# Reordering of cross-engine work around attention softmax, the norms and the start of the MoE layer (routing, first gather, overflow bookkeeping)

A Trainium2 kernel in raw Bass, reviewed for correctness before it was run.

## The reference

~~~python
import jax, jax.numpy as jnp
from jax import lax
import numpy as np
D_MODEL = 1024
BATCH = 1
SEQ = 256
DEPTH = 2
HEAD_DIM = 64
N_Q_HEADS = 8
N_KV_HEADS = 2
GQA_GROUP = N_Q_HEADS // N_KV_HEADS
ATTN_WIDTH = N_Q_HEADS * HEAD_DIM
KV_WIDTH = N_KV_HEADS * HEAD_DIM
WINDOW = 128
BLOCK = 128
CONV_WIDTH = D_MODEL - ATTN_WIDTH
CONV_KERNEL = 31
IN_PROJ_WIDTH = ATTN_WIDTH + 2 * KV_WIDTH + 2 * CONV_WIDTH
D_FF_DENSE = 2816
N_EXPERTS = 8
TOP_K = 2
D_FF_EXPERT = 3584
N_DENSE = (DEPTH + 1) // 2
N_MOE = DEPTH // 2
NORM_EPS = 1e-6
kernel_name = "hybrid_swa_sink_conformer_moe"
def rms_norm(x, g):
    xf = x.astype(jnp.float32)
    y = xf * lax.rsqrt(jnp.mean(xf * xf, axis=-1, keepdims=True) + NORM_EPS)
    return (y * g.astype(jnp.float32)).astype(x.dtype)
def layer_norm(x, g, b):
    xf = x.astype(jnp.float32)
    mu = jnp.mean(xf, axis=-1, keepdims=True)
    var = jnp.mean(jnp.square(xf - mu), axis=-1, keepdims=True)
    y = (xf - mu) * lax.rsqrt(var + NORM_EPS)
    return (y * g.astype(jnp.float32) + b.astype(jnp.float32)).astype(x.dtype)
def alibi_slopes():
    h = jnp.arange(1, N_Q_HEADS + 1, dtype=jnp.float32)
    return jnp.exp2(-8.0 * h / N_Q_HEADS)
def sliding_window_attention(q, k, v, sinks):
    B, S = q.shape[0], q.shape[1]
    nb = S // BLOCK
    qb = q.reshape(B, nb, BLOCK, N_KV_HEADS, GQA_GROUP, HEAD_DIM)
    def band(t):
        t = t.reshape(B, nb, BLOCK, N_KV_HEADS, HEAD_DIM)
        prev = jnp.pad(t, ((0, 0), (1, 0), (0, 0), (0, 0), (0, 0)))[:, :-1]
        return jnp.concatenate([prev, t], axis=2)
    kb, vb = band(k), band(v)
    scores = jnp.einsum('bnqkgd,bnskd->bnkgqs', qb, kb,
                        preferred_element_type=jnp.float32) * (HEAD_DIM ** -0.5)
    dist = (jnp.arange(BLOCK)[:, None] + BLOCK) - jnp.arange(2 * BLOCK)[None, :]
    valid = (dist >= 0) & (dist < WINDOW)
    first_blk_pad = (jnp.arange(nb)[:, None, None] == 0) & (jnp.arange(2 * BLOCK) < BLOCK)[None, None, :]
    valid = valid[None] & ~first_blk_pad
    slopes = alibi_slopes().reshape(N_KV_HEADS, GQA_GROUP)
    scores = scores - slopes[:, :, None, None] * dist.astype(jnp.float32)
    scores = jnp.where(valid[None, :, None, None], scores, -jnp.inf)
    sink = jnp.broadcast_to(sinks.astype(jnp.float32).reshape(N_KV_HEADS, GQA_GROUP, 1, 1),
                            scores.shape[:-1] + (1,))
    probs = jax.nn.softmax(jnp.concatenate([scores, sink], axis=-1), axis=-1)[..., :-1]
    out = jnp.einsum('bnkgqs,bnskd->bnqkgd', probs.astype(v.dtype), vb)
    return out.reshape(B, S, ATTN_WIDTH)
def conformer_conv(u, gate, w_dw, b_dw, ln_g, ln_b):
    h = u * jax.nn.sigmoid(gate)
    hp = jnp.pad(h, ((0, 0), (CONV_KERNEL - 1, 0), (0, 0)))
    h = lax.conv_general_dilated(hp, w_dw[:, None, :].astype(h.dtype), window_strides=(1,),
                                 padding='VALID', dimension_numbers=('NWC', 'WIO', 'NWC'),
                                 feature_group_count=CONV_WIDTH) + b_dw
    h = layer_norm(h, ln_g, ln_b)
    return jax.nn.silu(h)
def dense_swiglu(h, w_gate, w_up, w_down):
    return (jax.nn.silu(h @ w_gate) * (h @ w_up)) @ w_down
def moe_swiglu(h, w_router, w_gate, w_up, w_down):
    B, S, D = h.shape
    t = h.reshape(-1, D)
    logits = (t @ w_router).astype(jnp.float32)
    top_v, top_i = lax.top_k(logits, TOP_K)
    top_w = jax.nn.softmax(top_v, axis=-1)
    combine = jnp.sum(jax.nn.one_hot(top_i, N_EXPERTS, dtype=jnp.float32) * top_w[..., None], axis=1)
    out = jnp.zeros_like(t)
    for e in range(N_EXPERTS):
        y = (jax.nn.silu(t @ w_gate[e]) * (t @ w_up[e])) @ w_down[e]
        out = out + combine[:, e:e + 1].astype(t.dtype) * y
    return out.reshape(B, S, D)
def setup_inputs(seed: int = 0) -> dict:
    key = jax.random.key(seed)
    ks = jax.random.split(key, 24)
    f32 = jnp.float32
    nrm = lambda k, shape, scale: jax.random.normal(k, shape, f32) * scale
    return {
        "x": nrm(ks[0], (BATCH, SEQ, D_MODEL), 1.0),
        "attn_norm_g": 1.0 + nrm(ks[1], (DEPTH, D_MODEL), 0.02),
        "w_in": nrm(ks[2], (DEPTH, D_MODEL, IN_PROJ_WIDTH), D_MODEL ** -0.5),
        "q_norm_g": 1.0 + nrm(ks[3], (DEPTH, HEAD_DIM), 0.02),
        "k_norm_g": 1.0 + nrm(ks[4], (DEPTH, HEAD_DIM), 0.02),
        "sinks": nrm(ks[5], (DEPTH, N_Q_HEADS), 0.5),
        "conv_w": nrm(ks[6], (DEPTH, CONV_KERNEL, CONV_WIDTH), CONV_KERNEL ** -0.5),
        "conv_b": nrm(ks[7], (DEPTH, CONV_WIDTH), 0.02),
        "conv_ln_g": 1.0 + nrm(ks[8], (DEPTH, CONV_WIDTH), 0.02),
        "conv_ln_b": nrm(ks[9], (DEPTH, CONV_WIDTH), 0.02),
        "w_out": nrm(ks[10], (DEPTH, D_MODEL, D_MODEL), D_MODEL ** -0.5),
        "ffn_norm_g": 1.0 + nrm(ks[11], (DEPTH, D_MODEL), 0.02),
        "dense_w_gate": nrm(ks[12], (N_DENSE, D_MODEL, D_FF_DENSE), D_MODEL ** -0.5),
        "dense_w_up": nrm(ks[13], (N_DENSE, D_MODEL, D_FF_DENSE), D_MODEL ** -0.5),
        "dense_w_down": nrm(ks[14], (N_DENSE, D_FF_DENSE, D_MODEL), D_FF_DENSE ** -0.5),
        "w_router": nrm(ks[15], (N_MOE, D_MODEL, N_EXPERTS), D_MODEL ** -0.5),
        "moe_w_gate": nrm(ks[16], (N_MOE, N_EXPERTS, D_MODEL, D_FF_EXPERT), D_MODEL ** -0.5),
        "moe_w_up": nrm(ks[17], (N_MOE, N_EXPERTS, D_MODEL, D_FF_EXPERT), D_MODEL ** -0.5),
        "moe_w_down": nrm(ks[18], (N_MOE, N_EXPERTS, D_FF_EXPERT, D_MODEL), D_FF_EXPERT ** -0.5),
    }
def reference(x, attn_norm_g, w_in, q_norm_g, k_norm_g, sinks, conv_w, conv_b, conv_ln_g,
              conv_ln_b, w_out, ffn_norm_g, dense_w_gate, dense_w_up, dense_w_down,
              w_router, moe_w_gate, moe_w_up, moe_w_down):
    B, S, _ = x.shape
    o_k = ATTN_WIDTH
    o_v = o_k + KV_WIDTH
    o_c = o_v + KV_WIDTH
    o_g = o_c + CONV_WIDTH
    for layer in range(DEPTH):
        h = rms_norm(x, attn_norm_g[layer])
        proj = h @ w_in[layer]
        q = proj[..., :o_k].reshape(B, S, N_Q_HEADS, HEAD_DIM)
        k = proj[..., o_k:o_v].reshape(B, S, N_KV_HEADS, HEAD_DIM)
        v = proj[..., o_v:o_c].reshape(B, S, N_KV_HEADS, HEAD_DIM)
        q = rms_norm(q, q_norm_g[layer])
        k = rms_norm(k, k_norm_g[layer])
        attn_out = sliding_window_attention(q, k, v, sinks[layer])
        conv_out = conformer_conv(proj[..., o_c:o_g], proj[..., o_g:], conv_w[layer],
                                  conv_b[layer], conv_ln_g[layer], conv_ln_b[layer])
        x = x + jnp.concatenate([attn_out, conv_out], axis=-1) @ w_out[layer]
        h = rms_norm(x, ffn_norm_g[layer])
        if layer % 2 == 0:
            i = layer // 2
            x = x + dense_swiglu(h, dense_w_gate[i], dense_w_up[i], dense_w_down[i])
        else:
            i = layer // 2
            x = x + moe_swiglu(h, w_router[i], moe_w_gate[i], moe_w_up[i], moe_w_down[i])
    return x
_drawn_inputs = setup_inputs
def setup_inputs(seed=0):
    import zlib
    import numpy as np
    out = dict(_drawn_inputs(seed))
    spreads = {}
    factors = {'q_norm_g': 3.058, 'k_norm_g': 5.324, 'sinks': 2.879}
    for name, (base, spread) in spreads.items():
        noise = np.random.default_rng([zlib.crc32(name.encode()), seed]).standard_normal(out[name].shape)
        drawn = base * np.exp(spread * noise) if base else spread * noise
        out[name] = __import__('jax').numpy.asarray(drawn.astype(out[name].dtype))
    for name, factor in factors.items():
        out[name] = (out[name] * factor).astype(out[name].dtype)
    return out
~~~

## The kernel before

This version passed the check below.

Parts that the change does not touch are left out, as marked.

~~~python
from contextlib import ExitStack
import concourse.bass as bass
from concourse import mybir
F32 = mybir.dt.float32
F32R = mybir.dt.float32r
I32 = mybir.dt.int32
ALU = mybir.AluOpType
ACT = mybir.ActivationFunctionType
AX = mybir.AxisListType
P = 128
WINDOW = 128
RAW_RING = 6
PART_RING = 3
SLOT = 2048
TERMS = ((0, 0), (0, 1), (1, 0))
def hybrid_trunk(nc, x, attn_norm_g, w_in, q_norm_g, k_norm_g, sinks, conv_w, conv_b, conv_ln_g,
                 conv_ln_b, w_out, ffn_norm_g, dense_w_gate, dense_w_up, dense_w_down,
                 w_router, moe_w_gate, moe_w_up, moe_w_down, out):
    _, S, D = x.shape
    L, _, IN_W = w_in.shape
    HD = q_norm_g.shape[1]
    NH = sinks.shape[1]
    TAPS, CW = conv_w.shape[1], conv_w.shape[2]
    AW = NH * HD
    KVW = (IN_W - AW - 2 * CW) // 2
    NKV = KVW // HD
    DFF = dense_w_gate.shape[2]
    NE, EFF = moe_w_gate.shape[1], moe_w_gate.shape[3]
    NB = S // P
    KC = D // P
    CC = CW // P
    HP = NH // 2
    PAD = TAPS - 1
    EPS = 1e-6
    NPRM = TAPS + 3
    assert NB == 2 and KC == 8 and CC == 4 and HD == 64 and NKV == 2 and NH == 8 and L == 2
    FRONT_SLOTS = 11
    DG = DFF // 256
    EG = EFF // 512
    S_FRONT = [0, FRONT_SLOTS + 3 * DG]
    S_DENSE = FRONT_SLOTS
    S_MOE = S_FRONT[1] + FRONT_SLOTS
    PAIR = 6 * 2 * EG
    S_OVER = S_MOE + NE * EG * 6
    OVER = 6 * EG
    def at(i, per, const):
        return const if i is None else i * per + const
    with ExitStack() as ctx:
        def sb(name, shape, dt=F32):
            return ctx.enter_context(nc.sbuf_tensor(name, shape, dt))
        def sem(name):
            return ctx.enter_context(nc.semaphore(name))
# ... lines 53 to 109 left out
        ps = ctx.enter_context(nc.psum_tensor("ps", [P, 8, 512], F32))
        MAX_OVER = (2 * S) // (P + 1)
        y_dram = nc.dram_tensor("y_slots", ((NE + MAX_OVER) * P, D), F32, kind="Internal").ap()
        zero_r = sb("zero_r", [P, P], F32R)
        CONST_LOADS = 16 * 11
        DVE_CONSTS = 5
        GATHER_AT = 3
# ... lines 117 to 129 left out
        HEAD_COLS = L * CC * NPRM
# ... lines 131 to 228 left out
        VAL, GATE = AW + 2 * KVW, AW + 2 * KVW + CW
        def passes_in_all(eng):
            eng.wait_ge(over_ready, 1)
            return eng.value_load(before_i[0:1, NE:NE + 1], min_val=0, max_val=MAX_OVER)
        def overflow_passes(eng, n_passes, one_pass):
            with eng.If(n_passes > 0):
                with eng.Fori(0, NE) as e:
# ... lines 236 to 248 left out
        def _(sp):
# ... lines 250 to 268 left out
            def dense_down(s, row, i=None):
                load(s, dd_v[:, bass.ds(row, 2), :], 2, i, 6)
            def gate_up(s, e, g, i, per):
                for n, v in enumerate((eg_v, eu_v)):
                    for j in range(2):
# ... lines 274 to 286 left out
            def constants():
                sp.dma_start(prm[0:TAPS, :, :], conv_w.rearrange("l k c -> k l c")).then_inc(consts_loaded, 16)
                for r, v in enumerate((conv_b, conv_ln_g, conv_ln_b)):
                    sp.dma_start(prm[TAPS + r:TAPS + r + 1, :, :], v.rearrange("(o l) c -> o l c", o=1)).then_inc(consts_loaded, 16)
                for r in range(2):
                    for n, g in enumerate((q_norm_g, k_norm_g)):
# ... lines 293 to 321 left out
        def _(pool):
# ... lines 323 to 327 left out
            pool.memset(tri[:, :], 1.0).then_inc(pool_consts, 1)
            pool.memset(tri8[:, :, :], 1.0).then_inc(pool_consts, 1)
            pool.iota(iota_c[:, :].bitcast(I32), pattern=[[1, P]], base=0, channel_multiplier=0).then_inc(pool_consts, 1)
            pool.iota(base_ei[:, :], pattern=[[P, NE]], base=0, channel_multiplier=0).then_inc(pool_consts, 1)
            pool.iota(ndist[:, :].bitcast(I32), pattern=[[1, 2 * P]], base=-P, channel_multiplier=-1).then_inc(pool_consts, 1)
# ... lines 333 to 335 left out
            pool.affine_select(out=tri8[:, :, :], in_=tri8[:, :, :], compare_op=ALU.is_ge, fill=0.0, base=-1,
                               pattern=[[1, NE], [-1, NE]], channel_multiplier=0).then_inc(pool_consts, 1)
            pool.tensor_copy(iota_c[:, :], iota_c[:, :].bitcast(I32)).then_inc(pool_consts, 1)
            pool.tensor_copy(base_e[:, :], base_ei[:, :]).then_inc(pool_consts, 1)
            pool.tensor_copy(ndist[:, :], ndist[:, :].bitcast(I32)).then_inc(pool_consts, 1)
# ... lines 341 to 346 left out
            def conv(l):
                for tap in range(1, TAPS):
                    n = TAPS * l + tap
                    pool.wait_ge(product_done, 2 * (n + 1))
                    if tap > 1:
                        pool.wait_ge(conv_pool, n - 1 - l)
                    pool.tensor_tensor(cacc[:, 2:4, :], cacc[:, 2:4, :], products[tap % 4], ALU.add).then_inc(conv_pool, 1)
                pool.wait_ge(conv_pool, (TAPS - 1) * (l + 1))
                pool.dma_start(gnorm[:, 1, :], ffn_norm_g[l].partition_broadcast(P)).then_inc(gain_loaded[1], 16)
            conv(0)
# ... lines 357 to 372 left out
            pool.wait_ge(rows_ready, 1)
            pool.wait_ge(w_low_done, n_passes * OVER + S_OVER)
            pool.sem_inc(passes_ended, 1)
            for r in range(2):
# ... lines 377 to 381 left out
        def _(act):
            def high(s, i=None, per=0):
# ... lines 384 to 386 left out
                act.activation(w_part[0][:, s % PART_RING, :], raw[:, s % RAW_RING, :], ACT.Copy).then_inc(w_high_done, 1)
            def norm(q, slots, split=True):
                for b in range(NB):
                    if q == 0:
# ... lines 391 to 396 left out
                for j in range(KC // 2):
# ... lines 398 to 403 left out
                    else:
                        act.activation(hT_plain[:, 2 * j:2 * j + 2, :], src, ACT.Copy).then_inc(hT_plain_done, 1)
            def multiply(l, first, end):
                for tap in range(first, end):
                    if tap > 4:
                        act.wait_ge(conv_pool, (TAPS - 1) * l + tap - 4)
                    for c in range(2, CC):
                        w = pcol[:, l, c, tap:tap + 1]
                        src = hpad[:, c, tap:tap + S]
                        if tap == 0:
                            act.activation(cacc[:, c, :], src, ACT.Identity, scale=w, bias=pcol[:, l, c, TAPS:TAPS + 1]).then_inc(product_done, 1)
                        else:
                            act.activation(products[tap % 4][:, c - 2, :], src, ACT.Copy, scale=w).then_inc(product_done, 1)
            def load_table(function):
                act.activation(warm[:, 0:1], eps_t[:, :], function)
            def front(l):
# ... lines 420 to 439 left out
                act.activation(q_sq, ps[:, 0:2, :], ACT.Square).then_inc(qk_sq_done, 1)
                multiply(l, 5, 8)
                load_table(ACT.Sqrt)
                act.wait_ge(w_used, b + 7)
                kv = ps[:, 2, :].rearrange("p (b n) -> p b n", b=NB)
                act.activation(k_sq, kv[:, :, 0:KVW], ACT.Square).then_inc(qk_sq_done, 1)
                act.wait_ge(qk_ss_done, 2 * l + 2)
                act.activation(qkr[:, :], qkss[:, :], ACT.Sqrt, scale=1.0 / HD, bias=eps_t[:, :]).then_inc(qk_rms_done, 1)
                multiply(l, 8, 10)
                multiply(l, 10, 11)
                act.wait_ge(qk_turned, 2 * l + 1)
                act.activation(kT[:, :, :], ps[:, 3, :].rearrange("p (g t) -> p g t", g=NKV), ACT.Copy, scale=qkg[:, 1, l:l + 1]).then_inc(qkT_done, 1)
                act.activation(v_sb[:, :, :], kv[:, :, KVW:2 * KVW], ACT.Copy).then_inc(v_done, 1)
                multiply(l, 11, 12)
                act.wait_ge(qk_turned, 2 * l + 2)
                act.activation(qT[:, :, :], ps[:, 4:6, :].rearrange("p a (j t) -> p (a j) t", j=2), ACT.Copy, scale=qkg[:, 0, l:l + 1]).then_inc(qkT_done, 1)
                multiply(l, 12, 16)
                high(b + 8)
                multiply(l, 16, 21)
                high(b + 9)
                multiply(l, 21, 23)
                for t in range(NB):
                    if t:
                        multiply(l, 23, 27)
                    act.wait_ge(max_done, NB * l + t + 1)
                    for h in range(NH):
                        act.activation(scores[t][:, h, :], scores[t][:, h, :], ACT.Exp, bias=mx[:, t, h:h + 1],
                                       accum_out=psums[:, t, h:h + 1]).then_inc(exp_done, 1)
                multiply(l, 27, TAPS)
                for m in range(3):
                    act.wait_ge(p_turned, 3 * l + m + 1)
                    bank = (4, 0, 2)[m]
                    act.activation(pT[:, m, :, :], ps[:, bank:bank + 2, :].rearrange("p a (h q) -> p (a h) q", h=4), ACT.Copy).then_inc(pT_done, 1)
                for t in range(NB):
                    act.wait_ge(pv_done, NB * l + t + 1)
                    act.activation(cat[0][:, 0:HP, t * P:(t + 1) * P], ps[:, 6 + t, :].rearrange("p (j q) -> p j q", j=HP), ACT.Copy).then_inc(cat_high_done, 1)
                load_table(ACT.Sqrt)
                act.wait_ge(ln_step, 2 * l + 1)
                act.activation(ln_sq, cacc[:, :, :], ACT.Square).then_inc(ln_sq_done, 1)
                act.wait_ge(ln_sum, 2 * l + 2)
                act.activation(ln_sd, ps[:, 1, 0:S], ACT.Sqrt, bias=eps_t[:, :]).then_inc(ln_sd_done, 1)
                high(b + 10)
                load_table(ACT.Silu)
                act.wait_ge(ln_step, 2 * l + 2)
                for c in range(CC):
                    act.activation(cacc[:, c, :], cacc[:, c, :], ACT.Silu, scale=pcol[:, l, c, TAPS + 1:TAPS + 2],
                                   bias=pcol[:, l, c, TAPS + 2:TAPS + 3]).then_inc(silu_c, 1)
                    if c % 2:
                        act.wait_ge(silu_c, CC * l + c + 1)
# ... lines 489 to 494 left out
            def expert_steps(s, n, e, experts, following, i, pers):
                per_s, per_n, per_e = pers
                for k in range(experts * EG):
# ... lines 498 to 513 left out
                    if k % EG == EG - 1:
                        x_ = e + k // EG
                        act.wait_ge(w_used, at(i, per_s, t + (2 if last else 6)))
                        act.wait_ge(y_free, at(i, per_e, x_ + 1))
                        act.activation(y_sb, ps[:, 4:6, :].rearrange("p a n -> p (a n)"), ACT.Copy).then_inc(y_copied, 1)
# ... lines 519 to 538 left out
                    act.wait_ge(prod_done, at(i, 2, u + 2))
                    act.activation(act_part[0][:, 1 - u, :], prod_t, ACT.Copy).then_inc(act_high_done, 1)
                    high(t + 5, i, 6)
            front(1)
            for j in range(2):
                high(S_MOE + j)
            norm(3, (S_MOE + 2,), split=False)
            act.wait_ge(zdiff_done, 1)
            act.activation(zt[:, :], zt[:, :], ACT.Exp).then_inc(z_done, 1)
            n_passes = passes_in_all(act)
            gather_high(None, 0, 0)
            high(S_MOE + 3)
            act.wait_ge(w_used, S_MOE + 2)
            act.activation(silu_t, ps[:, 0, :], ACT.Silu).then_inc(silu_done, 1)
            high(S_MOE + 4)
            high(S_MOE + 5)
            with act.Fori(0, NE // 2 - 1) as i:
                expert_steps(S_MOE + 4, 0, 0, 2, True, i, (PAIR, 2 * EG, 2))
            expert_steps(S_MOE + 4 + (NE // 2 - 1) * PAIR, (NE - 2) * EG, NE - 2, 2, False, None, (0, 0, 0))
            def one_pass(e, m):
                for j in range(3):
                    high(S_OVER + j, m, OVER)
# ... lines 561 to 565 left out
                high(S_OVER + 5, m, OVER)
                expert_steps(S_OVER + 4, NE * EG, NE, 1, False, m, (OVER, EG, 1))
            overflow_passes(act, n_passes, one_pass)
        @block.vector
        def _(dve):
            steps = [0]
            def link(ins):
                steps[0] += 1
                ins.then_inc(dve_step, 1)
                dve.wait_ge(dve_step, steps[0])
            def low(s, i=None, per=0):
                dve.wait_ge(w_high_done, at(i, per, s + 1))
                r, q = s % RAW_RING, s % PART_RING
                dve.tensor_tensor(w_part[1][:, q, :], raw[:, r, :], w_part[0][:, q, :], ALU.subtract).then_inc(w_low_done, 1)
            def norm(q, slots, split=True):
                for b in range(NB):
                    if q > 0:
                        if b == 0:
                            dve.wait_ge(block0_projected, q)
                        else:
                            dve.wait_ge(w_used, (S_DENSE, S_FRONT[1], S_MOE)[q - 1])
                        dve.tensor_tensor(xr[:, b, :], xr[:, b, :], ps[:, 4 + 2 * b:6 + 2 * b, :].rearrange("p a n -> p (a n)"), ALU.add).then_inc(x_added, 1)
                    dve.wait_ge(rms_done, 2 * q + b + 1)
                    link(dve.reciprocal(rstd[:, q, b:b + 1], rms[:, q, b:b + 1]))
                    dve.wait_ge(gain_loaded[q % 2], 16 * (q // 2 + 1))
                    dve.scalar_tensor_tensor(out=h_td[:, b, :], in0=xr[:, b, :], scalar=rstd[:, q, b:b + 1],
                                             in1=gnorm[:, q % 2, :], op0=ALU.mult, op1=ALU.mult).then_inc(h_done, 1)
                for slot in (() if split else slots):
                    low(slot)
                if split:
                    for j in range(KC // 2):
                        if j % 2 == 0 and j // 2 < len(slots):
                            low(slots[j // 2])
                        dve.wait_ge(hT_high_done, 4 * q + j + 1)
                        dve.tensor_tensor(hT[1][:, 2 * j:2 * j + 2, :], ps[:, j, :].rearrange("p (k t) -> p k t", k=2),
                                          hT[0][:, 2 * j:2 * j + 2, :], ALU.subtract).then_inc(hT_low_done, 1)
            def conv(l, first, end):
                for tap in range(first, end):
                    for c in range(2):
                        n = 2 * (TAPS * l + tap) + c
                        w = pcol[:, l, c, tap:tap + 1]
                        src = hpad[:, c, tap:tap + S]
                        if tap == 0:
                            dve.tensor_scalar(cacc[:, c, :], src, w, pcol[:, l, c, TAPS:TAPS + 1],
                                              ALU.mult, ALU.add).then_inc(conv_dve, 1)
                        else:
                            dve.wait_ge(conv_dve, n - 1)
                            dve.scalar_tensor_tensor(out=cacc[:, c, :], in0=src, scalar=w, in1=cacc[:, c, :],
                                                     op0=ALU.mult, op1=ALU.add).then_inc(conv_dve, 1)
            def bias_and_max(l, t):
                n = P * (t + 1)
                dve.wait_ge(pool_consts, 12)
                dve.wait_ge(scored, NB * l + t + 1)
                banks = ps[:, 0:4, :] if t else ps[:, 6:8, :]
                raw_s = banks.rearrange("p a (h s) -> p (a h) s", s=n)
                for h in range(NH):
                    dve.scalar_tensor_tensor(out=scores[t][:, h, 0:n], in0=ndist[:, 2 * P - n:2 * P], scalar=2.0 ** (-8.0 * (h + 1) / NH),
                                             in1=raw_s[:, head_place(h), :], op0=ALU.mult, op1=ALU.add).then_inc(biased, 1)
                dve.tensor_copy(scores[t][:, :, n], sink_b[:, l, :]).then_inc(biased, 1)
                dve.wait_ge(biased, (NH + 1) * (NB * l + t + 1))
                link(dve.tensor_reduce(mx[:, t, :], scores[t], AX.X, ALU.max))
                dve.tensor_scalar(mx[:, t, :], mx[:, t, :], -1.0, None, ALU.mult).then_inc(max_done, 1)
            def normalise(l, t):
                n = P * (t + 1)
                dve.wait_ge(exp_done, NH * (NB * l + t + 1))
                link(dve.reciprocal(pinv[:, t, :], psums[:, t, :]))
                dve.tensor_tensor(scores[t][:, :, 0:n], scores[t][:, :, 0:n],
                                  pinv[:, t, :].unsqueeze(2).to_broadcast([P, NH, n]), ALU.mult).then_inc(probs_done, 1)
            def front(l):
                b = S_FRONT[l]
# ... lines 636 to 642 left out
                dve.wait_ge(sig_done, l + 1)
                dve.tensor_tensor(hpad[:, :, PAD:PAD + S], ps[:, 4:6, :].rearrange("p a (c t) -> p (a c) t", c=2), sig, ALU.mult).then_inc(glu_done, 1)
                dve.wait_ge(glu_done, l + 1)
                low(b + 6)
                if l == 0:
                    dve.wait_ge(prm_turned, 1)
                    dve.tensor_copy(pcol[:, :, :, :].rearrange("p l c n -> p (l c n)"), ps[:, 3, 0:HEAD_COLS]).then_inc(prm_ready, 1)
                    dve.tensor_scalar(qkg[:, 0, :], ps[:, 3, HEAD_COLS:HEAD_COLS + L], HD ** -0.5, None, ALU.mult).then_inc(prm_ready, 1)
                    dve.tensor_copy(qkg[:, 1, :], ps[:, 3, HEAD_COLS + L:HEAD_COLS + 2 * L]).then_inc(prm_ready, 1)
                    dve.wait_ge(prm_ready, 3)
# ... lines 653 to 655 left out
                dve.wait_ge(qk_sq_done, 2 * l + 1)
                dve.tensor_reduce(qkss[:, 0:NB * NH], q_sq.rearrange("p b (h d) -> p (b h) d", d=HD), AX.X, ALU.add).then_inc(qk_ss_done, 1)
                conv(l, 5, 7)
                dve.wait_ge(qk_sq_done, 2 * l + 2)
                dve.tensor_reduce(qkss[:, NB * NH:], k_sq.rearrange("p b (h d) -> p (b h) d", d=HD), AX.X, ALU.add).then_inc(qk_ss_done, 1)
                dve.wait_ge(qk_rms_done, l + 1)
                link(dve.reciprocal(qkr[:, :], qkr[:, :]))
                kr = qkr[:, NB * NH:].rearrange("p (b g) -> p b g", b=NB).unsqueeze(3).to_broadcast([P, NB, NKV, HD])
                k_ps = ps[:, 2, :].rearrange("p (b m d) -> p b m d", b=NB, d=HD)[:, :, 0:NKV, :]
                for r in range(2):
                    dve.tensor_tensor(kdup[:, :, :, r, :], k_ps, kr, ALU.mult).then_inc(qk_ready, 1)
                q3 = q_n.rearrange("p b (h d) -> p (b h) d", d=HD)
                dve.tensor_tensor(q3, ps[:, 0:2, :].rearrange("p b (h d) -> p (b h) d", d=HD),
                                  qkr[:, 0:NB * NH].unsqueeze(2).to_broadcast([P, NB * NH, HD]), ALU.mult).then_inc(qk_ready, 1)
                conv(l, 7, 13)
                low(b + 7)
                conv(l, 13, 16)
                bias_and_max(l, 0)
                conv(l, 16, 20)
                bias_and_max(l, 1)
                normalise(l, 0)
                conv(l, 20, 24)
                normalise(l, 1)
                conv(l, 24, TAPS)
                for t in range(NB):
                    dve.wait_ge(cat_high_done, 4 * l + t + 1)
                    dve.tensor_tensor(cat[1][:, 0:HP, t * P:(t + 1) * P], ps[:, 6 + t, :].rearrange("p (j q) -> p j q", j=HP),
                                      cat[0][:, 0:HP, t * P:(t + 1) * P], ALU.subtract).then_inc(cat_low_done, 1)
                low(b + 8)
                dve.wait_ge(ln_sum, 2 * l + 1)
                dve.tensor_tensor(cacc[:, :, :], cacc[:, :, :], ps[:, 0, 0:S].unsqueeze(1).to_broadcast([P, CC, S]), ALU.subtract).then_inc(ln_step, 1)
                low(b + 9)
                dve.wait_ge(ln_sd_done, l + 1)
                link(dve.reciprocal(ln_r, ln_sd))
                dve.tensor_tensor(cacc[:, :, :], cacc[:, :, :], ln_r.unsqueeze(1).to_broadcast([P, CC, S]), ALU.mult).then_inc(ln_step, 1)
                low(b + 10)
                for c in range(0, CC, 2):
                    dve.wait_ge(cat_high_done, 4 * l + 3 + c // 2)
                    dve.tensor_tensor(cat[1][:, CC + c:CC + c + 2, :], cacc[:, c:c + 2, :], cat[0][:, CC + c:CC + c + 2, :], ALU.subtract).then_inc(cat_low_done, 1)
            def route():
                dve.wait_ge(routed, 1)
                link(dve.tensor_copy(lg[:, :, :], ps[:, 4, 0:NB * NE].rearrange("p (b e) -> p b e", b=NB)))
                for b in range(NB):
                    mine = lg[:, b, :].unsqueeze(2).to_broadcast([P, NE, NE])
                    other = lg[:, b, :].unsqueeze(1).to_broadcast([P, NE, NE])
                    link(dve.tensor_tensor(cmp_a[:, b], other, mine, ALU.is_gt))
                    link(dve.tensor_tensor(cmp_b[:, b], other, mine, ALU.is_equal))
                    link(dve.tensor_tensor(cmp_b[:, b], cmp_b[:, b], tri8[:, :, :], ALU.mult))
                    link(dve.tensor_tensor(cmp_a[:, b], cmp_a[:, b], cmp_b[:, b], ALU.add))
                link(dve.tensor_reduce(rank[:, :, :], cmp_a[:, :, :, :], AX.X, ALU.add))
                for r in range(2):
                    link(dve.tensor_scalar(selr[:, r], rank[:, :, :], float(r), None, ALU.is_equal))
                dve.tensor_tensor(sel[:, :, :], selr[:, 0], selr[:, 1], ALU.add).then_inc(sel_done, 1)
                for r in range(2):
                    link(dve.tensor_tensor(tmp8[:, r], selr[:, r], lg[:, :, :], ALU.mult))
                link(dve.tensor_reduce(top_l[:, :, :], tmp8[:, :, :, :], AX.X, ALU.add))
                dve.tensor_tensor(zt[:, :], top_l[:, 1], top_l[:, 0], ALU.subtract).then_inc(zdiff_done, 1)
                dve.wait_ge(counted, 1)
                link(dve.tensor_copy(pos[:, :, :], ps[:, 5, 0:NB * NE].rearrange("p (b e) -> p b e", b=NB)))
                link(dve.scalar_tensor_tensor(out=possel[:, :, :], in0=pos[:, :, :], scalar=1.0, in1=sel[:, :, :], op0=ALU.add, op1=ALU.mult))
                link(dve.tensor_scalar(possel[:, :, :], possel[:, :, :], -1.0, None, ALU.add))
                for b in range(NB):
                    dve.tensor_tensor(onehot[:, b], iota_c[:, :].unsqueeze(1).to_broadcast([P, NE, P]),
                                      possel[:, b, :].unsqueeze(2).to_broadcast([P, NE, P]), ALU.is_equal).then_inc(onehot_done, 1)
                link(dve.tensor_scalar(over_f[:, :], ps[:, 5, NB * NE:(NB + 1) * NE], float(P), None, ALU.is_gt))
                link(dve.tensor_copy(over_i[:, :], over_f[:, :]))
                link(dve.tensor_tensor(cmp_a[:, 0], tri8[:, :, :], over_f[:, :].unsqueeze(1).to_broadcast([P, NE, NE]), ALU.mult))
                link(dve.tensor_reduce(before_f[:, 0:NE], cmp_a[:, 0], AX.X, ALU.add))
                link(dve.tensor_reduce(before_f[:, NE:NE + 1], over_f[:, :], AX.X, ALU.add))
                dve.tensor_copy(before_i[:, :], before_f[:, :]).then_inc(over_ready, 1)
                link(dve.tensor_scalar(row_d[:, :], before_f[:, 0:NE], float(P), float(P * (NE - 1)), ALU.mult, ALU.add))
                link(dve.tensor_tensor(row_d[:, :], row_d[:, :], base_e[:, :], ALU.subtract))
                for b in range(NB):
                    link(dve.scalar_tensor_tensor(out=rank[:, b], in0=pos[:, b], scalar=float(P), in1=row_d[:, :], op0=ALU.is_ge, op1=ALU.mult))
                    link(dve.tensor_tensor(pos[:, b], pos[:, b], rank[:, b], ALU.add))
                    link(dve.tensor_tensor(pos[:, b], pos[:, b], base_e[:, :], ALU.add))
                for r in range(2):
                    link(dve.tensor_tensor(tmp8[:, r], selr[:, r], pos[:, :, :], ALU.mult))
                link(dve.tensor_reduce(row_f[:, :, :], tmp8[:, :, :, :], AX.X, ALU.add))
                dve.tensor_copy(row_i[:, :, :], row_f[:, :, :]).then_inc(rows_ready, 1)
                dve.wait_ge(z_done, 1)
                link(dve.tensor_scalar(den[:, :], zt[:, :], 1.0, None, ALU.add))
                link(dve.reciprocal(top_w[:, 0], den[:, :]))
                link(dve.tensor_tensor(top_w[:, 1], zt[:, :], top_w[:, 0], ALU.mult))
            def gather_low(i, per, e):
                for j in range(2):
# ... lines 742 to 745 left out
            def expert_steps(s, n, e, experts, following, i, pers):
                per_s, per_n, per_e = pers
                for k in range(experts * EG):
# ... lines 749 to 758 left out
                    low(t + 5, i, per_s)
                    if k % EG == GATHER_AT and (k // EG + 1 < experts or following):
                        gather_low(i, per_e, e + k // EG + 1)
                    dve.wait_ge(w_used, at(i, per_s, t + 4))
                    dve.wait_ge(silu_done, at(i, per_n, DG + n + k + 2))
                    dve.tensor_tensor(prod_t, ps[:, 1, :], silu_t, ALU.mult).then_inc(prod_done, 1)
                    low(t + 6, i, per_s)
                    low(t + 7, i, per_s)
            dve.memset(eps_t[:, :], EPS).then_inc(dve_consts, 1)
            dve.memset(ones[:, :], 1.0).then_inc(dve_consts, 1)
            dve.memset(mean_w[:, :], 1.0 / CW).then_inc(dve_consts, 1)
            dve.memset(hpad[:, :, 0:PAD], 0.0).then_inc(dve_consts, 1)
            dve.memset(zero_r[:, :].bitcast(F32), 0.0).then_inc(dve_consts, 1)
            front(0)
            b = S_DENSE
            low(b)
            low(b + 1)
            norm(1, (b + 2,))
            low(b + 3)
            dve.wait_ge(w_used, b + 2)
            dve.wait_ge(silu_done, 1)
            dve.tensor_tensor(prod_t, ps[:, 1, :], silu_t, ALU.mult).then_inc(prod_done, 1)
            dve.wait_ge(act_high_done, 1)
            dve.tensor_tensor(act_part[1][:, 0, :], prod_t, act_part[0][:, 0, :], ALU.subtract).then_inc(act_low_done, 1)
            low(b + 4)
            with dve.Fori(0, (DG - 1) // 2) as i:
                for u in range(2):
# ... lines 786 to 788 left out
                    dve.wait_ge(silu_done, at(i, 2, u + 2))
                    dve.wait_ge(act_low_done, at(i, 2, u + 1))
                    dve.tensor_tensor(prod_t, ps[:, 2 * (1 - u) + 1, :], silu_t, ALU.mult).then_inc(prod_done, 1)
                    low(t + 4, i, 6)
                    dve.wait_ge(act_high_done, at(i, 2, u + 2))
                    dve.tensor_tensor(act_part[1][:, 1 - u, :], prod_t, act_part[0][:, 1 - u, :], ALU.subtract).then_inc(act_low_done, 1)
                    low(t + 5, i, 6)
            front(1)
            low(S_MOE)
            low(S_MOE + 1)
            norm(3, (S_MOE + 2,), split=False)
            route()
            n_passes = passes_in_all(dve)
            gather_low(None, 0, 0)
            low(S_MOE + 3)
            low(S_MOE + 4)
            dve.wait_ge(w_used, S_MOE + 4)
            dve.wait_ge(silu_done, DG + 1)
            dve.tensor_tensor(prod_t, ps[:, 1, :], silu_t, ALU.mult).then_inc(prod_done, 1)
            low(S_MOE + 5)
            with dve.Fori(0, NE // 2 - 1) as i:
                expert_steps(S_MOE + 4, 0, 0, 2, True, i, (PAIR, 2 * EG, 2))
            expert_steps(S_MOE + 4 + (NE // 2 - 1) * PAIR, (NE - 2) * EG, NE - 2, 2, False, None, (0, 0, 0))
            def one_pass(e, m):
                dve.tensor_scalar(pos[:, :, :], possel[:, :, :], -float(P), None, ALU.add).then_inc(shifted, 1)
                dve.wait_ge(shifted, m + 1)
                for b in range(NB):
                    dve.tensor_tensor(onehot[:, b], iota_c[:, :].unsqueeze(1).to_broadcast([P, NE, P]),
                                      pos[:, b, :].unsqueeze(2).to_broadcast([P, NE, P]), ALU.is_equal).then_inc(onehot_done, 1)
                for j in range(3):
                    low(S_OVER + j, m, OVER)
# ... lines 820 to 823 left out
                dve.wait_ge(silu_done, at(m, EG, DG + NE * EG + 1))
                dve.tensor_tensor(prod_t, ps[:, 1, :], silu_t, ALU.mult).then_inc(prod_done, 1)
                low(S_OVER + 5, m, OVER)
                expert_steps(S_OVER + 4, NE * EG, NE, 1, False, m, (OVER, EG, 1))
            overflow_passes(dve, n_passes, one_pass)
            for r in range(2):
                for b in range(NB):
# ... lines 831 to 833 left out
                    dve.scalar_tensor_tensor(out=xr[:, b, :], in0=y_rows[:, 2 * r + b, :], scalar=top_w[:, r, b:b + 1],
                                             in1=xr[:, b, :], op0=ALU.mult, op1=ALU.add).then_inc(combined, 1)
        @block.tensor
        def _(pe):
            def mm(out_, lhsT, rhs, start, stop=False):
                return pe.matmul(out_, lhsT, rhs, start=start, stop=stop, skip_group_check=True)
            def terms(out_, tokens, tidx, weights, widx, start, stop, weights_move=True):
# ... lines 841 to 845 left out
                return last
            def slot(s, k, i=None, per=0):
                pe.wait_ge(w_low_done, at(i, per, s + 1))
                return [part_slot(0, s, k), part_slot(1, s, k)]
# ... lines 850 to 859 left out
            def front(l):
# ... lines 861 to 930 left out
                def project(j):
# ... lines 932 to 938 left out
                    last.then_inc(w_used, 1)
                pe.wait_ge(conv_dve, 2 * TAPS * (l + 1))
                pe.wait_ge(conv_pool, (TAPS - 1) * (l + 1))
                for c in range(CC):
                    last = mm(ps[:, 0, 0:S], mean_w[:, :], cacc[:, c, :], c == 0, c == CC - 1)
# ... lines 944 to 973 left out
            def gather(i, per, e, e_reg):
                for j in range(2):
# ... lines 976 to 979 left out
                    last.then_inc(gathered, 1)
            def gate_up(s, r, i, per):
                for m in range(2):
                    for j in range(2):
# ... lines 984 to 1029 left out
            with pe.Fori(0, (DG - 1) // 2) as i:
                for u in range(2):
                    t = b + 2 + 3 * u
                    dense_gate_up(t, 1 - u, i)
                    pe.wait_ge(act_low_done, at(i, 2, u + 1))
                    dense_down(t + 2, u, False, False, i)
            pe.wait_ge(act_low_done, DG)
            dense_down(S_FRONT[1] - 1, 0, False, True)
            front(1)
            norm_turn(3)
            pe.wait_ge(hT_plain_done, 4)
            for t in range(NB):
                for k in range(KC):
                    last = mm(ps[:, 4, t * NE:(t + 1) * NE], hT_plain[:, k, t * P:(t + 1) * P], wr[:, k, :], k == 0 and t == 0, k == KC - 1)
            last.then_inc(routed, 1)
            pe.wait_ge(sel_done, 1)
            pe.wait_ge(pool_consts, 12)
            mm(ps[:, 5, 0:NE], tri[:, :], sel[:, 0, :], True, True)
            mm(ps[:, 5, NE:2 * NE], tri[:, :], sel[:, 1, :], False)
            mm(ps[:, 5, NE:2 * NE], ones[:, :], sel[:, 0, :], False, True)
            mm(ps[:, 5, 2 * NE:3 * NE], ones[:, :], sel[:, 0, :], False)
            mm(ps[:, 5, 2 * NE:3 * NE], ones[:, :], sel[:, 1, :], False, True).then_inc(counted, 1)
            pe.wait_ge(onehot_done, 2)
            gather(None, 0, 0, 0)
            pe.wait_ge(xg_low_done, 2)
            n_passes = passes_in_all(pe)
            gate_up(S_MOE, 0, None, 0)
            pe.wait_ge(prod_done, DG + 1)
            turn_act()
            with pe.Fori(0, NE // 2 - 1) as i:
                expert_steps(S_MOE + 4, 0, 0, 2, True, i, (PAIR, 2 * EG, 2), lambda k: i * 2 + k)
            expert_steps(S_MOE + 4 + (NE // 2 - 1) * PAIR, (NE - 2) * EG, NE - 2, 2, False, None, (0, 0, 0), lambda k: NE - 2 + k)
            def one_pass(e, m):
                pe.wait_ge(onehot_done, at(m, 2, 4))
                gather(m, 1, NE, e)
                pe.wait_ge(silu_done, at(m, EG, DG + NE * EG))
                pe.wait_ge(prod_done, at(m, EG, DG + NE * EG))
                pe.wait_ge(xg_low_done, at(m, 2, 2 * (NE + 1)))
                gate_up(S_OVER, 0, m, OVER)
                pe.wait_ge(prod_done, at(m, EG, DG + NE * EG + 1))
                turn_act()
                expert_steps(S_OVER + 4, NE * EG, NE, 1, False, m, (OVER, EG, 1), None)
            overflow_passes(pe, n_passes, one_pass)
_INS = ["x", "attn_norm_g", "w_in", "q_norm_g", "k_norm_g", "sinks", "conv_w", "conv_b", "conv_ln_g", "conv_ln_b", "w_out",
        "ffn_norm_g", "dense_w_gate", "dense_w_up", "dense_w_down", "w_router", "moe_w_gate", "moe_w_up", "moe_w_down"]
def kernel(**inputs):
    import numpy as np
    import concourse.bacc as bacc
    from concourse.bass_utils import run_bass_kernel_spmd
    nc = bacc.Bacc("TRN2", target_bir_lowering=False, num_devices=1)
    arrays, args = {}, []
    for name in _INS:
        a = np.ascontiguousarray(inputs[name])
        arrays[f"in_{name}"] = a
        args.append(nc.dram_tensor(f"in_{name}", a.shape, mybir.dt.from_np(a.dtype), kind="ExternalInput").ap())
    args.append(nc.dram_tensor("out", inputs["x"].shape, F32, kind="ExternalOutput").ap())
# ... lines 1086 to 1089 left out
~~~

## The change

The change aims to shorten the stretches in which one engine idles for another. In attention, the Exp table is loaded early, block 0 is normalised before block 1's bias and max, and weight splits move away from critical chains. In the MoE layer, routing compares both token blocks at once, publishes the selection earlier and builds expert 0's one-hot first. The overflow and row bookkeeping moves into `place()`, so that the first gather and first gate/up product no longer wait for it.

~~~diff
--- before.py
+++ after.py
@@ -455,18 +455,18 @@
                 act.activation(qT[:, :, :], ps[:, 4:6, :].rearrange("p a (j t) -> p (a j) t", j=2), ACT.Copy, scale=qkg[:, 0, l:l + 1]).then_inc(qkT_done, 1)
                 multiply(l, 12, 16)
                 high(b + 8)
                 multiply(l, 16, 21)
-                high(b + 9)
-                multiply(l, 21, 23)
+                load_table(ACT.Exp)
                 for t in range(NB):
                     if t:
-                        multiply(l, 23, 27)
+                        multiply(l, 21, 26)
                     act.wait_ge(max_done, NB * l + t + 1)
                     for h in range(NH):
                         act.activation(scores[t][:, h, :], scores[t][:, h, :], ACT.Exp, bias=mx[:, t, h:h + 1],
                                        accum_out=psums[:, t, h:h + 1]).then_inc(exp_done, 1)
-                multiply(l, 27, TAPS)
+                multiply(l, 26, TAPS)
+                high(b + 9)
                 for m in range(3):
                     act.wait_ge(p_turned, 3 * l + m + 1)
                     bank = (4, 0, 2)[m]
                     act.activation(pT[:, m, :, :], ps[:, bank:bank + 2, :].rearrange("p a (h q) -> p (a h) q", h=4), ACT.Copy).then_inc(pT_done, 1)
@@ -544,11 +544,11 @@
                 high(S_MOE + j)
             norm(3, (S_MOE + 2,), split=False)
             act.wait_ge(zdiff_done, 1)
             act.activation(zt[:, :], zt[:, :], ACT.Exp).then_inc(z_done, 1)
-            n_passes = passes_in_all(act)
             gather_high(None, 0, 0)
             high(S_MOE + 3)
+            n_passes = passes_in_all(act)
             act.wait_ge(w_used, S_MOE + 2)
             act.activation(silu_t, ps[:, 0, :], ACT.Silu).then_inc(silu_done, 1)
             high(S_MOE + 4)
             high(S_MOE + 5)
@@ -577,29 +577,31 @@
                 dve.wait_ge(w_high_done, at(i, per, s + 1))
                 r, q = s % RAW_RING, s % PART_RING
                 dve.tensor_tensor(w_part[1][:, q, :], raw[:, r, :], w_part[0][:, q, :], ALU.subtract).then_inc(w_low_done, 1)
             def norm(q, slots, split=True):
-                for b in range(NB):
-                    if q > 0:
+                if q > 0:
+                    for b in range(NB):
                         if b == 0:
                             dve.wait_ge(block0_projected, q)
                         else:
                             dve.wait_ge(w_used, (S_DENSE, S_FRONT[1], S_MOE)[q - 1])
                         dve.tensor_tensor(xr[:, b, :], xr[:, b, :], ps[:, 4 + 2 * b:6 + 2 * b, :].rearrange("p a n -> p (a n)"), ALU.add).then_inc(x_added, 1)
+                for b in range(NB):
                     dve.wait_ge(rms_done, 2 * q + b + 1)
                     link(dve.reciprocal(rstd[:, q, b:b + 1], rms[:, q, b:b + 1]))
                     dve.wait_ge(gain_loaded[q % 2], 16 * (q // 2 + 1))
                     dve.scalar_tensor_tensor(out=h_td[:, b, :], in0=xr[:, b, :], scalar=rstd[:, q, b:b + 1],
                                              in1=gnorm[:, q % 2, :], op0=ALU.mult, op1=ALU.mult).then_inc(h_done, 1)
-                for slot in (() if split else slots):
-                    low(slot)
                 if split:
                     for j in range(KC // 2):
-                        if j % 2 == 0 and j // 2 < len(slots):
+                        if q == 0 and j % 2 == 0:
                             low(slots[j // 2])
                         dve.wait_ge(hT_high_done, 4 * q + j + 1)
                         dve.tensor_tensor(hT[1][:, 2 * j:2 * j + 2, :], ps[:, j, :].rearrange("p (k t) -> p k t", k=2),
                                           hT[0][:, 2 * j:2 * j + 2, :], ALU.subtract).then_inc(hT_low_done, 1)
+                if q > 0:
+                    for slot in slots:
+                        low(slot)
             def conv(l, first, end):
                 for tap in range(first, end):
                     for c in range(2):
                         n = 2 * (TAPS * l + tap) + c
@@ -671,10 +673,10 @@
                 low(b + 7)
                 conv(l, 13, 16)
                 bias_and_max(l, 0)
                 conv(l, 16, 20)
+                normalise(l, 0)
                 bias_and_max(l, 1)
-                normalise(l, 0)
                 conv(l, 20, 24)
                 normalise(l, 1)
                 conv(l, 24, TAPS)
                 for t in range(NB):
@@ -694,30 +696,32 @@
                     dve.tensor_tensor(cat[1][:, CC + c:CC + c + 2, :], cacc[:, c:c + 2, :], cat[0][:, CC + c:CC + c + 2, :], ALU.subtract).then_inc(cat_low_done, 1)
             def route():
                 dve.wait_ge(routed, 1)
                 link(dve.tensor_copy(lg[:, :, :], ps[:, 4, 0:NB * NE].rearrange("p (b e) -> p b e", b=NB)))
-                for b in range(NB):
-                    mine = lg[:, b, :].unsqueeze(2).to_broadcast([P, NE, NE])
-                    other = lg[:, b, :].unsqueeze(1).to_broadcast([P, NE, NE])
-                    link(dve.tensor_tensor(cmp_a[:, b], other, mine, ALU.is_gt))
-                    link(dve.tensor_tensor(cmp_b[:, b], other, mine, ALU.is_equal))
-                    link(dve.tensor_tensor(cmp_b[:, b], cmp_b[:, b], tri8[:, :, :], ALU.mult))
-                    link(dve.tensor_tensor(cmp_a[:, b], cmp_a[:, b], cmp_b[:, b], ALU.add))
+                mine = lg[:, :, :].unsqueeze(3).to_broadcast([P, NB, NE, NE])
+                other = lg[:, :, :].unsqueeze(2).to_broadcast([P, NB, NE, NE])
+                dve.tensor_tensor(cmp_a[:, :, :, :], other, mine, ALU.is_gt)
+                link(dve.tensor_tensor(cmp_b[:, :, :, :], other, mine, ALU.is_equal))
+                link(dve.tensor_tensor(cmp_b[:, :, :, :], cmp_b[:, :, :, :], tri8[:, :, :].unsqueeze(1).to_broadcast([P, NB, NE, NE]), ALU.mult))
+                link(dve.tensor_tensor(cmp_a[:, :, :, :], cmp_a[:, :, :, :], cmp_b[:, :, :, :], ALU.add))
                 link(dve.tensor_reduce(rank[:, :, :], cmp_a[:, :, :, :], AX.X, ALU.add))
+                link(dve.tensor_scalar(sel[:, :, :], rank[:, :, :], 2.0, None, ALU.is_lt))
+                dve.sem_inc(sel_done, 1)
                 for r in range(2):
                     link(dve.tensor_scalar(selr[:, r], rank[:, :, :], float(r), None, ALU.is_equal))
-                dve.tensor_tensor(sel[:, :, :], selr[:, 0], selr[:, 1], ALU.add).then_inc(sel_done, 1)
                 for r in range(2):
                     link(dve.tensor_tensor(tmp8[:, r], selr[:, r], lg[:, :, :], ALU.mult))
                 link(dve.tensor_reduce(top_l[:, :, :], tmp8[:, :, :, :], AX.X, ALU.add))
                 dve.tensor_tensor(zt[:, :], top_l[:, 1], top_l[:, 0], ALU.subtract).then_inc(zdiff_done, 1)
                 dve.wait_ge(counted, 1)
                 link(dve.tensor_copy(pos[:, :, :], ps[:, 5, 0:NB * NE].rearrange("p (b e) -> p b e", b=NB)))
                 link(dve.scalar_tensor_tensor(out=possel[:, :, :], in0=pos[:, :, :], scalar=1.0, in1=sel[:, :, :], op0=ALU.add, op1=ALU.mult))
                 link(dve.tensor_scalar(possel[:, :, :], possel[:, :, :], -1.0, None, ALU.add))
-                for b in range(NB):
-                    dve.tensor_tensor(onehot[:, b], iota_c[:, :].unsqueeze(1).to_broadcast([P, NE, P]),
-                                      possel[:, b, :].unsqueeze(2).to_broadcast([P, NE, P]), ALU.is_equal).then_inc(onehot_done, 1)
+                for e0, e1 in ((0, 1), (1, NE)):
+                    for b in range(NB):
+                        dve.tensor_tensor(onehot[:, b, e0:e1], iota_c[:, :].unsqueeze(1).to_broadcast([P, e1 - e0, P]),
+                                          possel[:, b, e0:e1].unsqueeze(2).to_broadcast([P, e1 - e0, P]), ALU.is_equal).then_inc(onehot_done, 1)
+            def place():
                 link(dve.tensor_scalar(over_f[:, :], ps[:, 5, NB * NE:(NB + 1) * NE], float(P), None, ALU.is_gt))
                 link(dve.tensor_copy(over_i[:, :], over_f[:, :]))
                 link(dve.tensor_tensor(cmp_a[:, 0], tri8[:, :, :], over_f[:, :].unsqueeze(1).to_broadcast([P, NE, NE]), ALU.mult))
                 link(dve.tensor_reduce(before_f[:, 0:NE], cmp_a[:, 0], AX.X, ALU.add))
@@ -771,10 +775,9 @@
             dve.memset(zero_r[:, :].bitcast(F32), 0.0).then_inc(dve_consts, 1)
             front(0)
             b = S_DENSE
             low(b)
-            low(b + 1)
-            norm(1, (b + 2,))
+            norm(1, (b + 1, b + 2))
             low(b + 3)
             dve.wait_ge(w_used, b + 2)
             dve.wait_ge(silu_done, 1)
             dve.tensor_tensor(prod_t, ps[:, 1, :], silu_t, ALU.mult).then_inc(prod_done, 1)
@@ -794,15 +797,16 @@
                     dve.tensor_tensor(act_part[1][:, 1 - u, :], prod_t, act_part[0][:, 1 - u, :], ALU.subtract).then_inc(act_low_done, 1)
                     low(t + 5, i, 6)
             front(1)
             low(S_MOE)
-            low(S_MOE + 1)
-            norm(3, (S_MOE + 2,), split=False)
+            norm(3, (S_MOE + 1,), split=False)
             route()
-            n_passes = passes_in_all(dve)
+            low(S_MOE + 2)
             gather_low(None, 0, 0)
             low(S_MOE + 3)
             low(S_MOE + 4)
+            place()
+            n_passes = passes_in_all(dve)
             dve.wait_ge(w_used, S_MOE + 4)
             dve.wait_ge(silu_done, DG + 1)
             dve.tensor_tensor(prod_t, ps[:, 1, :], silu_t, ALU.mult).then_inc(prod_done, 1)
             low(S_MOE + 5)
@@ -1051,17 +1055,18 @@
             mm(ps[:, 5, 2 * NE:3 * NE], ones[:, :], sel[:, 1, :], False, True).then_inc(counted, 1)
             pe.wait_ge(onehot_done, 2)
             gather(None, 0, 0, 0)
             pe.wait_ge(xg_low_done, 2)
+            gate_up(S_MOE, 0, None, 0)
+            pe.wait_ge(onehot_done, 4)
             n_passes = passes_in_all(pe)
-            gate_up(S_MOE, 0, None, 0)
             pe.wait_ge(prod_done, DG + 1)
             turn_act()
             with pe.Fori(0, NE // 2 - 1) as i:
                 expert_steps(S_MOE + 4, 0, 0, 2, True, i, (PAIR, 2 * EG, 2), lambda k: i * 2 + k)
             expert_steps(S_MOE + 4 + (NE // 2 - 1) * PAIR, (NE - 2) * EG, NE - 2, 2, False, None, (0, 0, 0), lambda k: NE - 2 + k)
             def one_pass(e, m):
-                pe.wait_ge(onehot_done, at(m, 2, 4))
+                pe.wait_ge(onehot_done, at(m, 2, 6))
                 gather(m, 1, NE, e)
                 pe.wait_ge(silu_done, at(m, EG, DG + NE * EG))
                 pe.wait_ge(prod_done, at(m, EG, DG + NE * EG))
                 pe.wait_ge(xg_low_done, at(m, 2, 2 * (NE + 1)))
~~~

## The check

The check is the build for the chip, then a run in the instruction-level simulator with its race detector on. The run must end, and the outputs must be finite and agree with the reference within bounds. The ways it can end:

A. it passes
B. a data race: two accesses to the same memory (SBUF, PSUM or DRAM) that nothing orders, a PSUM bank conflict among them
C. a semaphore race: a wait that different increments can meet, or an increment or clear that is not ordered with a wait and can change what the wait sees
D. deadlock or hang: instructions wait on each other for ever, whether the build finds the cycle, the simulator stops, or the run times out
E. NaN or inf turns up in an output or on the way
F. wrong values: finite, but they differ from the reference by more than the check allows
G. a read of memory that was never written or still holds another tile's data, or an access out of bounds
H. the build refuses the kernel: no space, an operand or instruction that the hardware rules do not allow, or a check of the builder such as low-precision accumulation
I. the chip stops the program with an error

## The review, before the run

With the shapes given, DG = 11, EG = 7, S_FRONT[1] = 44 and S_MOE = 55.

**MoE start: the place that deserves the least trust.** `over_ready` has one visible producer, `dve.tensor_copy(before_i[:, :], before_f[:, :]).then_inc(over_ready, 1)`. That line now lies in `place()`. `passes_in_all` opens with `eng.wait_ge(over_ready, 1)`, so each engine that calls it stops there in program order.

- **Vector order after `route()`:** `low(S_MOE + 2)`, `gather_low(None, 0, 0)`, `low(S_MOE + 3)`, `low(S_MOE + 4)`, `place()`. Each `low(s)` begins with `dve.wait_ge(w_high_done, at(i, per, s + 1))`. With `i` None, `low(S_MOE + 4)` therefore needs `w_high_done` ≥ 60.
- **Scalar order:** `high` for slots 55 and 56, slot 57 around `norm(3, ...)`, `gather_high`, `high(S_MOE + 3)` for slot 58, then `passes_in_all(act)`. Only after that come the `w_used` wait, the Silu and `high(S_MOE + 4)`. Each `high` adds one, so `w_high_done` is 59 when Scalar reaches `over_ready`.

Scalar waits for `over_ready`, which Vector raises only behind `low(S_MOE + 4)`. That `low` waits for the 60th `high`, which stands behind Scalar's own wait. This is a closed cycle.

Tensor cannot break it. It runs `gate_up(S_MOE, ...)` on slots 55 to 58, passes `onehot_done` ≥ 4, and then stops in `passes_in_all(pe)`. The semaphore it could still raise, `w_used`, is not what either stuck engine waits for.

The old order had no such cycle. `over_ready` was raised inside `route()`, before `low(S_MOE + 3)` and `low(S_MOE + 4)`. The path has no data-dependent branch before it, so every input reaches it.

**Things that could fail earlier.**

- **Attention:** `normalise(l, 0)` needs eight exps of block 0. These need only `max_done` from `bias_and_max(l, 0)`, which precedes it. Scalar's block 1 exps wait for `bias_and_max(l, 1)`, which waits for nothing after those exps. No cycle.
- **PSUM in attention:** the first probability transpose uses banks 4 and 5, which the `qT` copy has already drained. Banks 0 to 3 receive block 1's probabilities, whose normalisation still follows the read of its raw scores. The Tensor waits are in omitted lines.
- **`multiply` ranges:** 16–21, 21–26 and 26–TAPS cover each tap once. Pool depends only on the products, so `conv_pool` advances.
- **`high(b + 9)`:** still between slots b+8 and b+10 and ahead of `low(b + 9)`.
- **Exp preload:** same `warm`/`eps_t` pattern as the other table loads.
- **Norms:** both residual adds now precede the reciprocals. The block 1 add waits on Tensor's projection, which needs nothing from this norm. The moved `low` calls keep slot order: 11, 12, 13, 14 at the dense start, then 55, 56, 57 at the MoE start. `slots[j // 2]` for q = 0 needs two slots from an omitted call.
- **Routing:** the first `cmp_a` comparison has no link of its own, but the linked `cmp_b` instruction comes after it on the same in-order engine, before `cmp_a` is read. The patterns have three free dimensions, as the existing `kdup` multiply does. `rank < 2` selects the same experts as `selr[0] + selr[1]`.
- **`sel_done`:** raised by a sequencer instruction, but after `link` has waited for the write to complete.
- **One-hot counts:** expert 0 gives 2 and the rest bring it to 4. The overflow pass then needs 6 + 2m, which matches `at(m, 2, 6)`.
- **Bank 5:** `over_f` is read before `over_ready`. Tensor's down products into banks 4 and 5 come after its `over_ready` wait.

No new source of NaN, wrong indexing or space pressure appears. What remains doubtful is hidden aliasing and how the race detector treats the unlinked comparison.

Chances: A 2%, B 3%, C 1%, D 91%, E 0.5%, F 1%, G 0.5%, H 0.5%, I 0.5%.

Forecast: D

## The result

The version deadlocked.

~~~text
DeadlockException: Deadlock detected!
simulate(): machine quiescent with 17 timeline(s) still parked — deadlock:
  core 0 I-1579: parked on SemWait { wait: SyncWait { sync_type: semaphore, id: 170, ant_name: Some("over_ready"), wait_mode: sem_ge_imm, wait_value: Some(1), wait_reg: None }, receive_overhead_ns: 8 }
  core 0 I-2208: parked on SemWait { wait: SyncWait { sync_type: semaphore, id: 170, ant_name: Some("over_ready"), wait_mode: sem_ge_imm, wait_value: Some(1), wait_reg: None }, receive_overhead_ns: 4 }
  core 0 I-239: parked on SemWait { wait: SyncWait { sync_type: semaphore, id: 115, ant_name: Some("w_low_done"), wait_mode: sem_ge_reg, wait_value: None, wait_reg: Some("SP_tmp_236") }, receive_overhead_ns: 0 }
  core 0 I-4054: parked on SemWait { wait: SyncWait { sync_type: semaphore, id: 114, ant_name: Some("w_high_done"), wait_mode: sem_ge_imm, wait_value: Some(60), wait_reg: None }, receive_overhead_ns: 7 }
  core 0 I-4055: parked on DeviceAcquire { device: Engine { engine: DVE, component: WAIT_STAGE }, role: OTHER, parts: DeviceParts { mask: 65535, mode: 0 } }
  core 0 I-4057: parked on DeviceAcquire { device: Engine { engine: DVE, component: WAIT_STAGE }, role: OTHER, parts: DeviceParts { mask: 65535, mode: 0 } }
  core 0 I-4059: parked on DeviceAcquire { device: Engine { engine: DVE, component: WAIT_STAGE }, role: OTHER, parts: DeviceParts { mask: 65535, mode: 0 } }
  core 0 I-4061: parked on DeviceAcquire { device: Engine { engine: DVE, component: WAIT_STAGE }, role: OTHER, parts: DeviceParts { mask: 65535, mode: 0 } }
  core 0 I-4063: parked on DeviceAcquire { device: Engine { engine: DVE, component: WAIT_STAGE }, role: OTHER, parts: DeviceParts { mask: 65535, mode: 0 } }
  core 0 I-4065: parked on DeviceAcquire { device: Engine { engine: DVE, component: WAIT_STAGE }, role: OTHER, parts: DeviceParts { mask: 65535, mode: 0 } }
  core 0 I-4066: parked on DeviceAcquire { device: Engine { engine: DVE, component: WAIT_STAGE }, role: OTHER, parts: DeviceParts { mask: 65535, mode: 0 } }
  core 0 I-4068: parked on DeviceAcquire { device: Engine { engine: DVE, component: WAIT_STAGE }, role: OTHER, parts: DeviceParts { mask: 65535, mode: 0 } }
  core 0 I-4076: parked on DeviceAcquire { device: Engine { engine: DVE, component: ISSUE_QUEUE }, role: OTHER, parts: DeviceParts { mask: 65535, mode: 0 } }
  core 0 I-6648: parked on SemWait { wait: SyncWait { sync_type: semaphore, id: 170, ant_name: Some("over_ready"), wait_mode: sem_ge_imm, wait_value: Some(1), wait_reg: None }, recei
~~~

## The repair

A later version passed the same check. Against the failing version:

~~~diff
--- before.py
+++ after.py
@@ -797,21 +797,21 @@
                     dve.tensor_tensor(act_part[1][:, 1 - u, :], prod_t, act_part[0][:, 1 - u, :], ALU.subtract).then_inc(act_low_done, 1)
                     low(t + 5, i, 6)
             front(1)
             low(S_MOE)
             norm(3, (S_MOE + 1,), split=False)
             route()
             low(S_MOE + 2)
             gather_low(None, 0, 0)
             low(S_MOE + 3)
-            low(S_MOE + 4)
             place()
             n_passes = passes_in_all(dve)
+            low(S_MOE + 4)
             dve.wait_ge(w_used, S_MOE + 4)
             dve.wait_ge(silu_done, DG + 1)
             dve.tensor_tensor(prod_t, ps[:, 1, :], silu_t, ALU.mult).then_inc(prod_done, 1)
             low(S_MOE + 5)
             with dve.Fori(0, NE // 2 - 1) as i:
                 expert_steps(S_MOE + 4, 0, 0, 2, True, i, (PAIR, 2 * EG, 2))
             expert_steps(S_MOE + 4 + (NE // 2 - 1) * PAIR, (NE - 2) * EG, NE - 2, 2, False, None, (0, 0, 0))
             def one_pass(e, m):
                 dve.tensor_scalar(pos[:, :, :], possel[:, :, :], -float(P), None, ALU.add).then_inc(shifted, 1)
~~~

## Why

**The lines.** The change takes the overflow bookkeeping out of `route()` and puts it in `place()`. That moves the only printed increment of `over_ready`: `dve.tensor_copy(before_i[:, :], before_f[:, :]).then_inc(over_ready, 1)`. The Vector stream calls `place()` after `low(S_MOE + 4)`.

**Code order on the two engines.** S_MOE is 55, so the contested slot S_MOE + 4 is slot 59.

- Scalar: `gather_high(None, 0, 0)`, `high(S_MOE + 3)`, `n_passes = passes_in_all(act)`, the `w_used` wait, the Silu, then `high(S_MOE + 4)`.
- Vector: `route()`, `low(S_MOE + 2)`, `gather_low(None, 0, 0)`, `low(S_MOE + 3)`, `low(S_MOE + 4)`, `place()`, `passes_in_all(dve)`.

**The cycle.** `passes_in_all` opens with `eng.wait_ge(over_ready, 1)`. When Scalar gets there it has issued `high` for slots 0 to 58, so `w_high_done` ends at 59. Vector's `low(S_MOE + 4)` waits with `dve.wait_ge(w_high_done, at(i, per, s + 1))`, which is 60.

The 60th increment comes from `high(S_MOE + 4)`, behind Scalar's wait on `over_ready`. The increment of `over_ready` is in `place()`, behind Vector's wait for 60. Neither engine can move.

**The message.** I-4054 is parked on `w_high_done` with `wait_value: Some(60)`, which is Vector's wait for slot 59. Eight later instructions are parked at `component: WAIT_STAGE` on the DVE and one at `ISSUE_QUEUE`; they stand behind it. I-1579, I-2208 and I-6648 are parked on `over_ready` ≥ 1. Scalar must be among them by the code above, and Tensor is by the lines that are printed, though part of its code is left out. The third is then an engine whose call is not printed.

I-239 waits on `w_low_done` with the register `SP_tmp_236`. By its name this is the Sync engine, probably held because Vector's splits have stopped. It looks like a follower: neither wait of the cycle is for a semaphore that a printed Sync line raises.

**The repair.** It moves one line, `low(S_MOE + 4)`, to below `place()` and `passes_in_all(dve)`. Ahead of `place()` the largest wait on `w_high_done` is now 59, from `low(S_MOE + 3)`. Scalar meets that before its own `passes_in_all`. Vector then raises `over_ready`, Scalar goes on to `high(S_MOE + 4)`, and `low(S_MOE + 4)` finds its 60.

This is a cure. It removes the cyclic dependency and drops no wait. Moving `passes_in_all(act)` below `high(S_MOE + 4)` might also open the cycle, but that is not run.

**What has nothing to do with it.** The repair leaves these as they were, and the check passes: the softmax reordering, the Exp preload, the split norm loops, the joint routing comparison with its unlinked first instruction, `sel_done` raised by `sem_inc`, the four one-hot increments and Tensor's moved `passes_in_all`. Scalar's later `passes_in_all` is one end of the cycle, but it is correct with the repair. Moving it back above `gather_high` would put `low(S_MOE + 3)` and probably `gather_low` into a cycle; this is not run.

**Not settled.** The tool text is cut off inside the 14th of its 17 timelines. It does not name the engine of each `over_ready` waiter, and it does not print the value in `SP_tmp_236`.

## On a chip

The fault would hang a chip as well: both waits are ordinary semaphore waits in the kernel, no other printed line raises `over_ready`, the 60th increment of `w_high_done` stands behind Scalar's wait, and Scalar and Vector keep their program order. The Trainium skill, page "Debugging Trainium Hangs", lists an unsatisfiable set of semaphore waits as a cause of hangs. No chip run is shown.

## The review in hindsight

The review was right. The deciding step was to follow the moved increment of `over_ready` to its new place and write out both engines' order around it. With numbers, `w_high_done` stands at 59 when Scalar stops and `low(S_MOE + 4)` needs 60. The tool printed both waits of the cycle: `wait_value: Some(60)` on `w_high_done`, and waits for 1 on `over_ready`.

Two supporting steps also held. It checked that Tensor could not break the cycle, because `w_used` is not what either engine waits for. It also weighed other suspicions, such as the unlinked `cmp_a` comparison, the early `sel_done` and the one-hot counts, and left open only hidden aliasing and how the race detector treats the first of these; the repaired version keeps all three and passes.

The review counted slot 57 as split "around `norm(3, ...)`", although the body of Scalar's `norm` is partly left out. The deadlock fits that count. No real flaw stands out.

## What to carry to other kernels

When the instruction that raises a semaphore is moved later in one engine's stream, list every wait it now stands behind. For each of those waits, find the increment that satisfies it and check that it does not stand, directly or through other engines' waits, behind a wait on the moved semaphore. With ring slots, do this with numbers: here one slot, 59 against 60, separated a version that runs from one that deadlocks. When a consumer's wait and a producer's increment are both moved in one change, check the pair together.
